# A change to a kernel

A Trainium2 kernel in raw Bass. Each change is traced through the code before it is run; then its result is given, and at the end why.

## The inputs

From the reference program:

~~~python
D_MODEL = 1024
BATCH = 1
SEQ = 512
DEPTH = 1
GRID_W = 64
CTX_LEN = 256
GLA_HEADS = 4
GLA_DK = 64
GLA_DV = 128
GLA_KEY = GLA_HEADS * GLA_DK
GLA_VAL = GLA_HEADS * GLA_DV
GLA_RANK = 16
GLA_CHUNK = 64
GATE_NORMALIZER = 16.0
POOL_WINDOWS = (2, 4, 8, 16)
POOL_GROUPS = 4
POOL_CH = 128
POOL_WIDTH = POOL_GROUPS * POOL_CH
N_BRANCHES = 2
N_EXPERTS = 16
D_EXPERT = 1024
EC_CAPACITY = 2
EPS = 1e-6
CTX_COLS = (GLA_KEY, GLA_VAL, GLA_RANK, GLA_RANK)
N_CTX_COLS = GLA_KEY + GLA_VAL + 2 * GLA_RANK
ALL_COLS = (N_CTX_COLS, GLA_KEY, GLA_VAL, POOL_WIDTH, N_BRANCHES * D_MODEL)
D_IN = N_CTX_COLS + GLA_KEY + GLA_VAL + POOL_WIDTH + N_BRANCHES * D_MODEL
DEPTH_2 = 2
HEAD_DIM = 64
ROPE_THETA = 10000.0
NORM_EPS = 1e-6
QUERY_BLOCK = 128
N_MEM = 256
SWA_HEADS = 8
SWA_KV_HEADS = 2
SWA_WINDOW = 128
NSA_HEADS = 8
NSA_KV_GROUPS = 2
NSA_CMP_BLOCK = 32
NSA_CMP_STRIDE = 16
NSA_SEL_BLOCK = 64
NSA_N_SEL = 16
NSA_WINDOW = 512
NSA_FORCE_BONUS = 1e4
MLA_HEADS = 8
N_BRANCH = 3
def setup_inputs(seed=0):
    out = dict(first_inputs(seed))
    for name, value in second_inputs(seed + 1).items():
        if name != "x":
            out[name + "_2"] = value
    return out
def setup_inputs(seed=0):
    import zlib
    import numpy as np
    out = dict(_drawn_inputs(seed))
    spreads = {}
    factors = {'ctx': 2.72,
     'c_ctx': 3.761,
     'norm1_g': 6.382,
     'norm2_g': 7.023,
     'b_decay': 6.935,
     'gla_norm_g': 8.0,
     'swa_sinks_2': 5.187,
     'nsa_pe_k_2': 8.0,
     'nsa_pe_v_2': 2.712,
     'mla_q_norm_2': 4.65,
     'mla_kv_norm_2': 2.802,
     'norm_xattn_2': 3.425}
    for name, (base, spread) in spreads.items():
        noise = np.random.default_rng([zlib.crc32(name.encode()), seed]).standard_normal(out[name].shape)
        drawn = base * np.exp(spread * noise) if base else spread * noise
        out[name] = jnp.asarray(drawn.astype(out[name].dtype))
    for name, factor in factors.items():
        out[name] = (out[name] * factor).astype(out[name].dtype)
    return out
~~~

## The kernel

This version passes the check below. Parts that the changes do not touch are left out, as marked.

~~~python
from contextlib import ExitStack
import concourse.bass as bass
from concourse import mybir
import numpy as np
F32 = mybir.dt.float32
I32 = mybir.dt.int32
U32 = mybir.dt.uint32
ALU = mybir.AluOpType
ACT = mybir.ActivationFunctionType
AX = mybir.AxisListType
P = 128
T, D, CTX, MEM = 512, 1024, 256, 256
KD, TT = D // P, T // P
DKH, DV, CHUNK = 64, 128, 64
WINDOWS = (2, 4, 8, 16)
ROWS, COLS = T // 64, 64
E, CAP, FE = 16, 2 * T // 16, 1024
# ... lines 18 to 23 stand in the diff
EPS = 1e-6
MASKED = -1e30
# ... lines 26 to 35 left out
def numbered(stages):
    first, n = {}, 0
    for name, count in stages:
        first[name] = n
        n += count
    return first, n
ONE, N_ONE = numbered([
    ("rms_x", 1), ("rms_c", 1), ("ada", 1), ("adaT", 1), ("pool", 4), ("k", 4), ("r", 2), ("q", 2), ("v", 2),
    ("poolw", 4), ("zk", 24), ("kv", 22), ("s", 16), ("rms_o", 4), ("merge", 32), ("out", 8),
# ... lines 45 to 55 stand in the diff
LAST_DOWN = max(t for t in range(8) if (LAY["down"] + t) % BANKS == 0)
def rope_order(n):
# ... lines 58 to 63 left out
def columns(parts):
    at, n = {}, 0
    for name, width in parts:
# ... lines 67 to 74 stand in the diff
PR1, N_PR1 = columns([("ada_b", 48), ("g1", 8), ("g2", 8), ("b_decay", 4), ("gn", 1), ("pool_scale", 4),
                      ("gf", 8), ("gfinal", 8), ("wup", 512), ("wrouter", 128), ("poolw", 512), ("c2", 16)])
PR2, N_PR2 = columns([("norm_mix", 8), ("norm_x", 8), ("norm_mem", 8), ("norm_ffn", 8), ("qn", 3), ("kvn", 2),
                      ("sinks", 8), ("pek", 32), ("pev", 32), ("w2k", P), ("w2v", P)])
def constants():
    c = np.zeros((P, N_CST), np.float32)
    r = np.arange(P)
    def put(arr, at, name, v):
        o, w = at[name]
        arr[:, o:o + w] = v
# ... lines 85 to 88 left out
    perm = np.zeros((P, P), np.float32)
    for m in range(P):
        perm[(m // 64) * 64 + (m % 64 + 32) % 64, m] = 1.0
    put(c, CST, "perm", perm)
    perm = np.zeros((P, P), np.float32)
    for m in range(64, 96):
        perm[64 + (m - 64 + 16) % 32, m] = 1.0
# ... lines 96 to 103 stand in the diff
    put(c, CST, "freqM", np.where((r >= 64) & (r < 96), f[r % 16], 0.0)[:, None])
    put(c, CST, "sign", np.where(r % 64 < 32, -1.0, 1.0)[:, None])
    put(c, CST, "signM", np.where(r % 32 < 16, -1.0, 1.0)[:, None])
    put(c, CST, "eps", EPS)
    c1 = np.zeros((P, N_CS1), np.float32)
    same = (r[:, None] // CHUNK) == (r[None, :] // CHUNK)
# ... lines 110 to 125 left out
def two_blocks(nc, stream, xT_d, ctxT_d, memT_d, pos_d, cst_d, cs1_d, cse_d, inv_d, pr1_d, pr2_d, out_d):
    ctx = ExitStack()
    with ctx:
        def sb(name, shape, dt=F32):
            return ctx.enter_context(nc.sbuf_tensor(name, shape, dt))
        def sem(name):
            return ctx.enter_context(nc.semaphore(name))
# ... lines 133 to 135 left out
        cst = sb("cst", [P, N_CST])
# ... lines 137 to 142 left out
        bank = ctx.enter_context(nc.psum_tensor("bank", [P, 8, 512], F32))
        ARENA = 28096
        arena = sb("arena", [P, ARENA])
        where = [0]
        def carve(n, dims=None, **sizes):
            a = arena[:, where[0]:where[0] + n]
            where[0] += n
            assert where[0] <= ARENA, where[0]
            return a.rearrange(dims, **sizes) if dims else a
# ... lines 152 to 185 left out
        where[0] = moe_from
# ... lines 187 to 195 left out
        rows = carve(4 * T, "p (a t) -> p a t", a=4)
# ... lines 197 to 201 left out
        where[0] = 0
        cosT, sinT, cosM, sinM = [carve(T) for _ in range(4)]
        pr2 = carve(N_PR2)
        Q = carve(4096, "p (m t) -> p m t", m=8)
        K = carve(4096, "p (m t) -> p m t", m=8)
        V = carve(2048)
        vtok = V[:, 0:TT * 408].rearrange("p (m n) -> p m n", m=TT)
# ... lines 209 to 226 stand in the diff
        hm = Q[:, 4:8, :].rearrange("p k t -> p (k t)").rearrange("p (k t) -> p k t", k=KD)
        mem = lat[:, 0:4, :].rearrange("p k t -> p (k t)").rearrange("p (k t) -> p k t", k=KD)
        def c_(name):
            o, w = CST[name]
            return cst[:, o:o + w]
# ... lines 232 to 234 left out
        def p2(name, i=None):
            o, w = PR2[name]
            return pr2[:, o:o + w] if i is None else pr2[:, o + i:o + i + 1]
# ... lines 238 to 241 left out
        slot_read = sem("slot_read")
# ... lines 243 to 251 left out
        made2, taken2 = sem("made2"), sem("taken2")
# ... lines 253 to 280 left out
        a_turned, aT_ready = sem("a_turned"), sem("aT_ready")
# ... lines 282 to 290 stand in the diff
        kheads_made = sem("kheads_made")
        out_sem = sem("out_sem")
        out_ready = sem("out_ready")
        class Numbers:
            def __init__(self, first, made_sem, taken_sem, base):
                self.first, self.made_sem, self.taken_sem, self.base = first, made_sem, taken_sem, base
            def no(self, name, t=0):
                return self.first[name] + t
            def bank(self, n):
                return bank[:, BANK0 + n % BANKS, :]
            def wait_made(self, eng, n):
                eng.wait_ge(self.made_sem, self.base + n + 1)
            def wait_taken(self, eng, n):
# ... lines 304 to 356 stand in the diff
            def wait_free(s):
# ... lines 358 to 373 left out
        def _(pe):
# ... lines 375 to 399 left out
            def mm(out, lhsT, rhs, start, stop, loose=False, free=True):
                ins = pe.matmul(out, lhsT, rhs, start=start, stop=stop, skip_group_check=loose)
                if W.owed and free and not stop:
                    ins.then_inc(slot_read, W.owed)
                    W.owed = 0
                return ins
# ... lines 406 to 476 left out
            def values(n, m):
# ... lines 478 to 646 left out
            for pair in range(E // 2):
# ... lines 648 to 661 left out
                for half in range(2):
                    pe.wait_ge(a_ready, pair * 2 + (half + 1))
# ... lines 664 to 676 left out
            for l in range(LAYERS):
                N[0] = Numbers(LAY, made2, taken2, l * N_LAY)
                no = N[0].no
                ub = l * N_UNITS
                sq0 = l * SQ_LAYER + SQ_ONE
                def rope(name, n_tiles, rhs, nk, perm, raw, m=P, normed=None):
                    for i, (what, j) in enumerate(rope_order(n_tiles)):
                        if what == "raw":
                            gemm(no(name, i), rhs, nk, normed=normed if i == 0 else None)
                        else:
                            b = begin(no(name, i))
                            N[0].wait_taken(pe, no(name, rope_order(n_tiles).index(("raw", j))))
# ... lines 689 to 737 stand in the diff
                        gemm(no(f"merge{b_no}", 2 * t + 1), lambda k: OT[:, k, :], 4)
                pe.wait_ge(x_made, l * KD + LAST_DOWN + 1)
                rms_sum(no("rms_mix"), sq0, KD)
# ... lines 741 to 749 left out
                for i in range(2):
                    b = begin(no("cmp", i))
                    pe.wait_ge(blocks_made, l * 2 + i + 1)
                    for j in range(32):
                        ins = mm(b[:, 0:NCMP], W.tile(), cmpb[:, j, :], j == 0, j == 31)
                    ins.then_inc(made2, 1)
# ... lines 756 to 764 stand in the diff
                for j in range(5):
# ... lines 766 to 771 left out
                mm(b, c_("permM"), lat[:, 5, :], True, True).then_inc(made2, 1)
# ... lines 773 to 781 left out
                N[0].wait_taken(pe, no("merge2", 15))
# ... lines 783 to 812 left out
        def _(act):
# ... lines 814 to 897 left out
            def take_xs(pair):
                for half in range(2):
                    act.wait_ge(xs_made, 2 * pair + half + 1)
                    act.activation(xsT[:, pair % 2, 4 * half:4 * half + 4, :].rearrange("p k c -> p (k c)"),
                                   bank[:, half, :], ACT.Copy).then_inc(xs_taken, 1)
            take_xs(0)
            for pair in range(E // 2):
                for half in range(2):
                    act.wait_ge(gate_made, pair * 2 + (half + 1))
                    act.activation(sg[:, half, :], bank[:, half, :], ACT.Silu).then_inc(silu_made, 1)
                if pair < E // 2 - 1:
                    take_xs(pair + 1)
                for half in range(2):
                    act.wait_ge(a_turned, pair * 2 + (half + 1))
                    act.activation(aT[:, 4 * half:4 * half + 4, :].rearrange("p k c -> p (k c)"),
                                   bank[:, 4 + half, :], ACT.Copy).then_inc(aT_ready, 1)
# ... lines 914 to 917 left out
            for l in range(LAYERS):
                N = Numbers(LAY, made2, taken2, l * N_LAY)
                no = N.no
                ub = l * N_UNITS
# ... lines 922 to 956 stand in the diff
                inv_root(N, no("rms_mix"), 0, D)
                N.wait_taken(act, no("v", 3))
                act.activation(sgate, vtok[:, :, 384:408], ACT.Sigmoid).then_inc(sgate_made, 1)
# ... lines 960 to 969 stand in the diff
                squares(lambda k: lat[:, k, :], 3, sq0 + 8, ready=lambda k: N.wait_taken(act, no("lat", k)))
# ... lines 971 to 986 left out
                squares(lambda k: x[:, k, :], KD, sq0 + 29, ready=lambda k: N.wait_taken(act, no("xo", k)))
# ... lines 988 to 994 left out
            act.activation(rstd[:, 0, :], rstd[:, 0, :], ACT.Exp, scale=-0.5).then_inc(rstd_made, 1)
# ... lines 996 to 1000 left out
        def _(pool):
# ... lines 1002 to 1005 left out
            for g, w in enumerate(WINDOWS):
                pool.wait_ge(pool_in, g + 1)
                u = pu[g].rearrange("p (r c) -> p r c", r=ROWS)
                src, at, lo = u, 0, 0
                s = 1
                lo, hi = 0, 80
                while s < w:
                    dst = pa[at][:, 0:640].rearrange("p (r c) -> p r c", r=ROWS)
# ... lines 1014 to 1017 left out
                    src, at, s = dst, 1 - at, 2 * s
                base = [pa[i].rearrange("p (r c) -> p r c", c=80)[:, :, 0:64] for i in range(2)]
                if at == 1:
# ... lines 1021 to 1023 left out
                    src = keep
# ... lines 1025 to 1028 left out
                src, at, s, lo, hi = base[0], 1, 1, 0, 24
                while s < w:
                    dst = base[at]
# ... lines 1032 to 1035 left out
                    src, at, s = dst, 1 - at, 2 * s
# ... lines 1037 to 1041 left out
        def _(dve):
# ... lines 1043 to 1045 left out
            def take(N, n, out, src=None, m=P, width=512):
                N.wait_made(dve, n)
                dve.tensor_copy(out, N.bank(n)[0:m, 0:width] if src is None else src).then_inc(N.taken_sem, 1)
# ... lines 1049 to 1181 left out
            def merge(N, name, t, i, first, gate_no):
# ... lines 1183 to 1187 left out
                half = sig[:, (i // 2) % 2, :]
# ... lines 1189 to 1251 left out
            take(N, n1("slotT"), slot_tok,
                 src=N.bank(n1("slotT"))[:, 0:TT * E].rearrange("p (m e) -> p m e", m=TT))
# ... lines 1254 to 1293 left out
            def spread(pair):
                for t in range(8):
                    dve.wait_ge(spread_made, 8 * pair + t + 1)
                    dve.scalar_tensor_tensor(out=x[:, t, :], in0=bank[:, 4 + t % 2, :], scalar=mods[:, 40 + t, 0:1],
                                             in1=x[:, t, :], op0=ALU.mult, op1=ALU.add).then_inc(spread_taken, 1)
            for pair in range(E // 2):
                if pair:
                    choose(pair - 1)
                for half in range(2):
                    dve.wait_ge(up_made, pair * 2 + (half + 1))
                    dve.wait_ge(silu_made, pair * 2 + (half + 1))
# ... lines 1305 to 1310 left out
                for half in range(2):
                    dve.wait_ge(y_made, pair * 2 + (half + 1))
# ... lines 1313 to 1318 left out
            norm(lambda k: x[:, k, :], lambda k: x[:, k, :], lambda k: p1("gf", k), 0, KD, inc=x_made)
# ... lines 1320 to 1325 stand in the diff
                ub = l * N_UNITS
                rs = l * R_LAYER + R_ONE
                def rope(name, n_tiles, raw, out, cos_, sin_, scaled, factor):
                    order = rope_order(n_tiles)
                    for i, (what, j) in enumerate(order):
# ... lines 1331 to 1333 left out
                        if what == "raw":
                            dve.tensor_scalar(raw(j), N.bank(n), factor if j < scaled else 1.0, None, ALU.mult
                                              ).then_inc(taken2, 1)
                            dr()
                            dve.tensor_tensor(rope1[:, j % 2, :], raw(j), cos_, ALU.mult)
                        else:
                            dve.tensor_tensor(rope2, N.bank(n), sin_, ALU.mult)
                            dr()
# ... lines 1342 to 1422 stand in the diff
                     lambda j: (Q[:, j, :] if j < 4 else K[:, 0, :]), cosT, sinT, 4, HD ** -0.5)
                for m in range(TT):
                    take(N, no("v", m), vtok[:, m, :], width=408)
# ... lines 1426 to 1434 left out
                def blocks(i, name):
                    src = K[:, 2 + i, :]
                    win = bass.AP(tensor=src.tensor, offset=src.offset, ap=[list(src.ap[0]), [1, 32], [16, NCMP]])
                    dve.tensor_tensor(cmpb, win, p2(name).rearrange("p (j o) -> p j o", o=1)
                                      .to_broadcast([P, 32, NCMP]), ALU.add).then_inc(blocks_made, 1)
                blocks(0, "pek")
                rope("b_fm", 6, lambda j: (Q[:, j, :] if j < 4 else K[:, j - 4, :]),
# ... lines 1442 to 1449 stand in the diff
                for j in range(5):
                    take(N, no("lat", j), lat[:, j, :])
# ... lines 1452 to 1462 left out
                dve.tensor_tensor(lat[:, 5, :], rope1[:, 0, :], rope2, ALU.add).then_inc(taken2, 1)
# ... lines 1464 to 1493 left out
                    dve.tensor_scalar(Q[:, j, :], N.bank(no("xq", j)), P ** -0.5, None, ALU.mult).then_inc(taken2, 1)
# ... lines 1495 to 1510 left out
def weight_stream(w):
    stream = np.zeros((SLOTS, P, SLOT * P), np.float32)
    at = [0]
    def put(block, tiles=1):
        s, c = divmod(at[0], SLOT)
        stream[s, 0:block.shape[0], c * P:c * P + block.shape[1]] = block
        at[0] += tiles
    def fm(m, c0, k=KD, width=P):
        for i in range(k):
            put(m[P * i:P * i + P, c0:c0 + width])
# ... lines 1521 to 1526 left out
        at[0] = slots * SLOT
# ... lines 1528 to 1557 left out
        for half, name in ((0, "w_gate_e"), (0, "w_up_e"), (1, "w_gate_e"), (1, "w_up_e"),
                           (0, "w_down_e"), (1, "w_down_e")):
# ... lines 1560 to 1562 left out
    for l in range(LAYERS):
# ... lines 1564 to 1566 left out
        def head_pairs(c0):
# ... lines 1568 to 1576 stand in the diff
        merge(0, "w_br_a_2")
        fm(win, 1280)
        fm(win, 1408)
# ... lines 1580 to 1593 left out
        for hh in range(HEADS):
            fm(w["mla_w_q_b_2"][l], MLA_D * hh, 3, MLA_D)
        for hh in range(HEADS):
# ... lines 1597 to 1619 left out
def small_weights(w):
    p1 = np.zeros((P, N_PR1), np.float32)
    def put(arr, at, name, v):
        o, n = at[name]
        arr[:, o:o + n] = v
# ... lines 1625 to 1635 left out
    p2 = np.zeros((LAYERS, P, N_PR2), np.float32)
# ... lines 1637 to 1647 left out
def kernel(**inputs):
# ... lines 1649 to 1652 left out
    p1, p2 = small_weights(w)
# ... lines 1654 to 1661 left out
    args = [nc.dram_tensor(name, a.shape, mybir.dt.from_np(a.dtype), kind="ExternalInput").ap()
            for name, a in arrays.items()]
    args.append(nc.dram_tensor("outT", (P, KD, T), F32, kind="ExternalOutput").ap())
# ... lines 1665 to 1667 left out
~~~

## The check

Each version is built for the chip and then run in the instruction-level simulator with its race detector on. The run must end, and the outputs must be finite and agree with the reference within bounds. A version can fail by a data race, a semaphore race, a deadlock, NaN or inf, wrong values, a read of memory that it has not written, or a refusal by the build. The simulator fills memory that was never written with NaN and refuses most reads of bytes that still belong to an earlier tile.

## Change 1, to the kernel above

~~~diff
--- before.py
+++ after.py
@@ -18,6 +18,7 @@
 LAYERS = 2
 HEADS, HD = 8, 64
 NCMP = (T - 32) // 16 + 1
+CB = 32
 FF = 2816
 NFF = FF // P
 MLA_D, MLA_R, MLA_C = 96, 384, 256
@@ -45,11 +46,11 @@
     ("rms_2", 1), ("h2k", 8), ("logits", 1), ("affT", 1), ("slotT", 1),
     ("rms_f", 1)])
 LAY, N_LAY = numbered([
-    ("rms_mix", 1), ("a_fm", 10), ("v", 4), ("ot0", 4), ("merge0", 16),
-    ("kcvc", 2), ("b_fm", 12), ("cmp", 4), ("ot1", 4), ("merge1", 16),
+    ("rms_mix", 1), ("a_fm", 10), ("v", 4), ("merge0", 16),
+    ("kcvc", 2), ("b_fm", 12), ("cmp", 4), ("merge1", 16),
     ("lat", 5), ("rms_q", 1), ("rms_kv", 1), ("kr", 2), ("q_fm", 16), ("k_fm", 8), ("v_mla", 4),
-    ("ot2", 4), ("rms_m", 1), ("merge2", 16), ("out", 8),
-    ("rms_x", 1), ("xk", 4), ("xv", 2), ("xq", 4), ("ot3", 4), ("xo", 8),
+    ("rms_m", 1), ("merge2", 16), ("out", 8),
+    ("rms_x", 1), ("xk", 4), ("xv", 2), ("xq", 4), ("xo", 8),
     ("rms_f", 1), ("gu", 2 * NFF), ("down", 8)])
 BANKS = 3
 BANK0 = 5
@@ -67,8 +68,8 @@
         at[name] = (n, width)
         n += width
     return at, n
-CST, N_CST = columns([("ident", P), ("ones", P), ("causal", P), ("recent", P), ("perm", P), ("permM", P),
-                      ("cmp_add", TT * NCMP), ("cmp_mul", TT * NCMP), ("freq", 1), ("freqM", 1),
+CST, N_CST = columns([("ident", P), ("ones", P), ("recent", P), ("causal", P), ("perm", P), ("permM", P),
+                      ("cmp_add", TT * CB), ("freq", 1), ("freqM", 1),
                       ("sign", 1), ("signM", 1), ("eps", 1)])
 CS1, N_CS1 = columns([("maskf", P), ("maskb", P), ("scan", 768)])
 CSE, N_CSE = columns([("iota", CAP), ("cidx", 1), ("pairsel", 8 * P)])
@@ -96,8 +97,9 @@
     put(c, CST, "permM", perm)
     t = np.arange(T).reshape(TT, P)
     ok = (16 * np.arange(NCMP)[None, None, :] + 31) <= t[:, :, None]
-    put(c, CST, "cmp_add", np.where(ok, 0.0, MASKED).transpose(1, 0, 2).reshape(P, -1))
-    put(c, CST, "cmp_mul", ok.astype(np.float32).transpose(1, 0, 2).reshape(P, -1))
+    add = np.full((TT, P, CB), MASKED / 10, np.float32)
+    add[:, :, 0:NCMP] = np.where(ok, 0.0, MASKED)
+    put(c, CST, "cmp_add", add.transpose(1, 0, 2).reshape(P, -1))
     f = (np.float32(10000.0) ** (-np.arange(32, dtype=np.float32) / np.float32(32))).astype(np.float32)
     put(c, CST, "freq", f[r % 32][:, None])
     f = (np.float32(10000.0) ** (-np.arange(16, dtype=np.float32) / np.float32(16))).astype(np.float32)
@@ -209,18 +211,19 @@
         vmla = V.rearrange("p (m n) -> p m n", m=TT)
         lat = carve(3072, "p (m t) -> p m t", m=6)
         OT = carve(2048, "p (m t) -> p m t", m=4)
-        otok = carve(1024, "p (b n) -> p b n", b=2)
-        probs = carve(3 * T, "p (b n) -> p b n", b=3)
-        probsT = carve(3 * T, "p (b n) -> p b n", b=3)
+        probs = carve(3 * 2 * T, "p (b g n) -> p b g n", b=3, g=2)
+        probsT = carve(2 * 2 * T, "p (b g n) -> p b g n", b=2, g=2)
         rope1 = carve(2 * T, "p (b n) -> p b n", b=2)
         rope2 = carve(T)
         sgate = carve(TT * 24, "p (m n) -> p m n", m=TT)
         cmpb = carve(32 * NCMP, "p (j c) -> p j c", j=32)
-        cmp1 = carve(4 * 32, "p (b n) -> p b n", b=4)
+        cmp_hid = carve(CB)
+        cmp_hid4 = carve(4 * CB, "p (t c) -> p t c", t=4)
+        kcmp = carve(CB)
         vcmp = carve(P)
-        small = carve(6 * 8, "p (a n) -> p a n", a=6)
-        nmax, nbias, den, esink, rden, coef = [small[:, i, :] for i in range(6)]
-        nsink = carve(8)
+        nbias = carve(4 * 8, "p (b n) -> p b n", b=4)
+        den = carve(4 * 8, "p (b n) -> p b n", b=4)
+        rden = carve(4 * 8, "p (b n) -> p b n", b=4)
         tables = arena[:, 0:4 * T]
         tables_early = h[:, 0:4, :].rearrange("p k t -> p (k t)")
         act_ff = arena[:, N_PR2 + 4 * T:N_PR2 + 4 * T + NFF * T].rearrange("p (f t) -> p f t", f=NFF)
@@ -282,9 +285,9 @@
         x_made = sem("x_made")
         ang_made, sin_made = sem("ang_made"), sem("sin_made")
         layer_done = sem("layer_done")
-        scored, biased, exped, cmp_masked = sem("scored"), sem("biased"), sem("exped"), sem("cmp_masked")
-        turned, turned_out, pv_made, o_taken = sem("turned"), sem("turned_out"), sem("pv_made"), sem("o_taken")
-        tok_done = sem("tok_done")
+        scored, biased, exped, scaled = sem("scored"), sem("biased"), sem("exped"), sem("scaled")
+        turned, turned_out, pv_made, o_out = sem("turned"), sem("turned_out"), sem("pv_made"), sem("o_out")
+        stat_made = sem("stat_made")
         sgate_made = sem("sgate_made")
         blocks_made, cmp_silu = sem("blocks_made"), sem("cmp_silu")
         lat_normed = sem("lat_normed")
@@ -304,53 +307,56 @@
                 eng.wait_ge(self.taken_sem, self.base + n + 1)
         def units():
             out = []
+            def pair(sec, qt, nk, kind, qk, values, outs, first=True, final=True, sink=None, gate=None, end=False):
+                nb = nk // P
+                pv = [(outs[i][0], outs[i][1], values[i][b], (0, P), i, slice(P * b, P * b + P),
+                       first and b == 0, final and b == nb - 1) for b in range(nb) for i in range(2)]
+                out.append(dict(sec=sec, qt=qt, nk=nk, nb=nb, kind=kind, sink=sink, gate=gate, end=end,
+                                s=[(i, slice(0, nk), q, k) for i, (q, k) in enumerate(qk)], pv=pv))
+            half = [slice(64 * g, 64 * g + 64) for g in range(2)]
             for qt in range(TT):
-                for hh in range(HEADS):
-                    g, t = hh // 4, hh % 4
-                    r = slice(64 * g, 64 * g + 64)
-                    k0 = max(0, qt - 1)
-                    out.append(dict(sec=0, qt=qt, h=hh, q=Q[r, t, P * qt:P * qt + P], k=K[r, 0, P * k0:P * (qt + 1)],
-                                    nk=P * (qt + 1 - k0), kind="window",
-                                    v=[vtok[:, j, 0:P] for j in range(k0, qt + 1)], vc=64 * g, sink=hh,
-                                    gate=None, first=True, col=64 * hh, last=hh == HEADS - 1))
+                now = slice(P * qt, P * qt + P)
+                k0 = max(0, qt - 1)
+                for t in range(4):
+                    pair(0, qt, P * (qt + 1 - k0), "window",
+                         [(Q[r, t, now], K[r, 0, P * k0:P * (qt + 1)]) for r in half],
+                         [[vtok[:, j, r] for j in range(k0, qt + 1)] for r in half],
+                         [(r, slice(P * t, P * t + P)) for r in half], sink=t, end=t == 3)
             for qt in range(TT):
-                for branch in range(3):
-                    for hh in range(HEADS):
-                        g, t = hh // 4, hh % 4
-                        r = slice(64 * g, 64 * g + 64)
-                        u = dict(sec=1, qt=qt, h=hh, sink=None, gate=(qt, 3 * hh + branch),
-                                 first=branch == 0, col=64 * hh, last=branch == 2 and hh == HEADS - 1)
-                        if branch == 0:
-                            u.update(q=Q[r, t, P * qt:P * qt + P], k=cmp1[r, 2, 0:NCMP], nk=NCMP, kind="cmp",
-                                     v=[vcmp[0:NCMP, :]], vc=64 * g)
-                        else:
-                            u.update(q=Q[r, 4 + t, P * qt:P * qt + P], k=K[r, branch - 1, 0:P * (qt + 1)],
-                                     nk=P * (qt + 1), kind="causal", vc=64 * g,
-                                     v=[vtok[:, j, P * branch:P * branch + P] for j in range(qt + 1)])
-                        out.append(u)
+                now = slice(P * qt, P * qt + P)
+                out.append(dict(sec=1, qt=qt, nk=4 * CB, nb=1, kind="cmp", sink=None, gate=0, end=False,
+                                s=[(g, slice(CB * t, CB * t + CB), Q[half[g], t, now], kcmp[half[g], :])
+                                   for t in range(4) for g in range(2)],
+                                pv=[(half[g], slice(P * t, P * t + P), vcmp[CB * t:CB * t + CB, half[g]],
+                                     (CB * t, CB * t + CB), g, slice(0, P), True, False)
+                                    for t in range(4) for g in range(2)]))
+                for t in range(4):
+                    for branch in (1, 2):
+                        pair(1, qt, P * (qt + 1), "causal",
+                             [(Q[r, 4 + t, now], K[r, branch - 1, 0:P * (qt + 1)]) for r in half],
+                             [[vtok[:, j, P * branch + r.start:P * branch + r.stop] for j in range(qt + 1)] for r in half],
+                             [(r, slice(P * t, P * t + P)) for r in half], first=False, final=branch == 2,
+                             gate=(3 * t + branch, 3 * (t + 4) + branch), end=t == 3 and branch == 2)
             for qt in range(TT):
-                for hh in range(HEADS):
-                    out.append(dict(sec=2, qt=qt, h=hh, q=Q[0:MLA_D, hh, P * qt:P * qt + P],
-                                    k=K[0:MLA_D, hh, 0:P * (qt + 1)], nk=P * (qt + 1),
-                                    kind="causal", v=[vmla[:, j, P * (hh // 2):P * (hh // 2) + P] for j in range(qt + 1)],
-                                    vc=64 * (hh % 2),
-                                    sink=None, gate=None, first=True, col=64 * hh, last=hh == HEADS - 1))
+                now = slice(P * qt, P * qt + P)
+                for t in range(4):
+                    pair(2, qt, P * (qt + 1), "causal",
+                         [(Q[0:MLA_D, hh, now], K[0:MLA_D, hh, 0:P * (qt + 1)]) for hh in (2 * t, 2 * t + 1)],
+                         [[vmla[:, j, 64 * hh:64 * hh + 64] for j in range(qt + 1)] for hh in (2 * t, 2 * t + 1)],
+                         [(r, slice(P * t, P * t + P)) for r in half], end=t == 3)
             for qt in range(TT):
-                for hh in range(4):
-                    out.append(dict(sec=3, qt=qt, h=hh, q=Q[:, hh, P * qt:P * qt + P], k=K[:, hh, 0:MEM], nk=MEM,
-                                    kind="full",
-                                    v=[vmla[:, j, P * hh:P * hh + P] for j in range(2)], vc=0,
-                                    sink=None, gate=None, first=True, col=P * hh, last=hh == 3))
+                now = slice(P * qt, P * qt + P)
+                for t in range(2):
+                    pair(3, qt, MEM, "full", [(Q[:, hh, now], K[:, hh, 0:MEM]) for hh in (2 * t, 2 * t + 1)],
+                         [[vmla[:, j, P * hh:P * hh + P] for j in range(2)] for hh in (2 * t, 2 * t + 1)],
+                         [(slice(0, P), slice(P * hh, P * hh + P)) for hh in (2 * t, 2 * t + 1)], end=t == 1)
             for i, u in enumerate(out):
                 u["n"] = i
-                u["nb"] = -(-u["nk"] // P)
-                u["w"] = 128 if u["sec"] == 3 else 64
+                u["og"] = 4 * u["sec"] + u["qt"]
             return out
         UNITS = units()
         N_UNITS = len(UNITS)
         SECTION = [[u for u in UNITS if u["sec"] == s] for s in range(4)]
-        N_CMPU = sum(u["kind"] == "cmp" for u in UNITS)
-        cmp_no = {u["n"]: i for i, u in enumerate(u for u in UNITS if u["kind"] == "cmp")}
         block = ctx.enter_context(nc.Block())
         @block.sync
         def _(sp):
@@ -689,49 +695,38 @@
                             mm(b[0:m, :], c_(perm)[0:m, 0:m], raw(j)[0:m], True, True).then_inc(made2, 1)
                 def attend(sec):
                     us = SECTION[sec]
-                    first = us[0]["n"]
-                    for s in range(len(us) + 5):
+                    for s in range(len(us) + 3):
                         if s < len(us):
                             u = us[s]
-                            n = u["n"]
-                            if s >= 3:
-                                pe.wait_ge(exped, ub + n - 2)
-                            mm(bank[:, n % 3, 0:u["nk"]], u["q"], u["k"], True, True).then_inc(scored, 1)
+                            n = ub + u["n"]
+                            if n >= 2:
+                                pe.wait_ge(exped, n - 1)
+                            for side, cols, q, k in u["s"]:
+                                ins = mm(bank[:, 2 * (n % 2) + side, cols], q, k, True, True, loose=True)
+                            ins.then_inc(scored, 1)
                         if 2 <= s <= len(us) + 1:
                             u = us[s - 2]
-                            n = u["n"]
-                            pe.wait_ge(exped, ub + n + 1)
-                            if u["kind"] == "cmp":
-                                pe.wait_ge(cmp_masked, l * N_CMPU + cmp_no[n] + 1)
-                            if s - 2 >= 2:
-                                pe.wait_ge(turned_out, ub + n - 1)
-                            for b in range(u["nb"]):
-                                w = min(P, u["nk"] - P * b)
-                                ins = pe.transpose(bank[0:w, 3 + n % 2, P * b:P * b + P],
-                                                   probs[:, n % 3, P * b:P * b + w], c_("ident"))
+                            n = ub + u["n"]
+                            pe.wait_ge(scaled, n + 1)
+                            if n >= 1:
+                                pe.wait_ge(turned_out, n)
+                            for side in range(2):
+                                for b in range(u["nb"]):
+                                    ins = pe.transpose(bank[:, 4 + side, P * b:P * b + P],
+                                                       probs[:, n % 3, side, P * b:P * b + P], c_("ident"))
                             ins.then_inc(turned, 1)
-                        if 4 <= s <= len(us) + 3:
-                            u = us[s - 4]
-                            n = u["n"]
-                            pe.wait_ge(turned_out, ub + n + 1)
-                            if s - 4 >= 2:
-                                pe.wait_ge(o_taken, ub + n - 1)
-                            for b in range(u["nb"]):
-                                w = min(P, u["nk"] - P * b)
-                                ins = mm(bank[:, 5 + n % 2, 0:P],
-                                         probsT[0:w, n % 3, P * b:P * b + P], u["v"][b], b == 0, b == u["nb"] - 1)
+                        if s >= 3:
+                            u = us[s - 3]
+                            n = ub + u["n"]
+                            og = l * 16 + u["og"]
+                            pe.wait_ge(turned_out, n + 1)
+                            if og >= 2:
+                                pe.wait_ge(o_out, og - 1)
+                            for part, cols, v, rows, side, block_, start, stop in u["pv"]:
+                                ins = mm(bank[part, 6 + og % 2, cols], v,
+                                         probsT[rows[0]:rows[1], n % 2, side, block_], start, stop, loose=True)
                             ins.then_inc(pv_made, 1)
-                        if s >= 5 and us[s - 5]["last"]:
-                            qt = us[s - 5]["qt"]
-                            n = no(f"ot{sec}", qt)
-                            if qt >= 1:
-                                N[0].wait_taken(pe, n - 1)
-                            b = bank[:, 7, :]
-                            pe.wait_ge(tok_done, l * 16 + 4 * sec + qt + 1)
-                            for k in range(4):
-                                ins = pe.transpose(b[:, P * k:P * k + P], otok[:, qt % 2, P * k:P * k + P], c_("ident"))
-                            ins.then_inc(made2, 1)
-                    N[0].wait_taken(pe, no(f"ot{sec}", 3))
+                    pe.wait_ge(o_out, l * 16 + 4 * sec + 4)
                 def merge(b_no):
                     for t in range(8):
                         gemm(no(f"merge{b_no}", 2 * t), xh, KD)
@@ -756,9 +751,9 @@
                     W.done()
                 pe.wait_ge(cmp_silu, l * 2 + 2)
                 b = begin(no("cmp", 2))
-                mm(b[:, 0:NCMP], p2("w2k"), cmp1[:, 0, 0:NCMP], True, True).then_inc(made2, 1)
+                mm(b[:, 0:CB], p2("w2k"), cmp_hid, True, True).then_inc(made2, 1)
                 b = begin(no("cmp", 3))
-                mm(b[0:NCMP, 0:P], cmp1[:, 1, 0:NCMP], p2("w2v"), True, True).then_inc(made2, 1)
+                mm(b[:, 0:P], cmp_hid4.rearrange("p t c -> p (t c)"), p2("w2v"), True, True).then_inc(made2, 1)
                 N[0].wait_taken(pe, no("cmp", 3))
                 attend(1)
                 merge(1)
@@ -922,35 +917,38 @@
                 sq0 = l * SQ_LAYER + SQ_ONE
                 def attend(sec):
                     us = SECTION[sec]
-                    for s in range(len(us) + 5):
+                    for s in range(len(us) + 3):
                         if s < len(us):
                             u = us[s]
-                            n = u["n"]
-                            act.wait_ge(biased, ub + n + 1)
-                            if s >= 3:
-                                act.wait_ge(turned, ub + n - 2)
-                            if u["sink"] is not None:
-                                act.activation(esink[:, n % 8:n % 8 + 1], p2("sinks", u["sink"]), ACT.Exp,
-                                               bias=nbias[:, n % 8:n % 8 + 1])
-                            act.activation(probs[:, n % 3, 0:u["nk"]], bank[:, n % 3, 0:u["nk"]], ACT.Exp,
-                                           bias=nbias[:, n % 8:n % 8 + 1],
-                                           accum_out=den[:, n % 8:n % 8 + 1]).then_inc(exped, 1)
-                        if 2 <= s <= len(us) + 1:
-                            u = us[s - 2]
-                            n = u["n"]
-                            act.wait_ge(turned, ub + n + 1)
-                            if s - 2 >= 3:
-                                act.wait_ge(pv_made, ub + n - 2)
-                            w = min(P, u["nk"])
-                            act.activation(probsT[0:w, n % 3, 0:P * u["nb"]], bank[0:w, 3 + n % 2, 0:P * u["nb"]],
-                                           ACT.Copy).then_inc(turned_out, 1)
-                        if s >= 5 and us[s - 5]["last"]:
-                            qt = us[s - 5]["qt"]
-                            n = no(f"ot{sec}", qt)
-                            N.wait_made(act, n)
+                            n = ub + u["n"]
+                            act.wait_ge(biased, n + 1)
+                            if u["kind"] == "cmp":
+                                p = probs[:, n % 3, :, 0:4 * CB]
+                                act.activation(p, p, ACT.Exp).then_inc(exped, 1)
+                            else:
+                                if n >= 3:
+                                    act.wait_ge(turned, n - 2)
+                                w = u["nk"] + (u["sink"] is not None)
+                                for side in range(2):
+                                    ins = act.activation(probs[:, n % 3, side, 0:w], bank[:, 2 * (n % 2) + side, 0:w],
+                                                         ACT.Exp, bias=nbias[:, n % 4, side:side + 1],
+                                                         accum_out=den[:, n % 4, side:side + 1])
+                                ins.then_inc(exped, 1)
+                        if 1 <= s <= len(us):
+                            u = us[s - 1]
+                            n = ub + u["n"]
+                            act.wait_ge(turned, n + 1)
+                            if n >= 2:
+                                act.wait_ge(pv_made, n - 1)
+                            act.activation(probsT[:, n % 2, :, 0:P * u["nb"]], bank[:, 4:6, 0:P * u["nb"]], ACT.Copy
+                                           ).then_inc(turned_out, 1)
+                        if s >= 3 and us[s - 3]["end"]:
+                            u = us[s - 3]
+                            qt = u["qt"]
+                            act.wait_ge(pv_made, ub + u["n"] + 1)
                             act.activation(OT[:, :, P * qt:P * qt + P],
-                                           bank[:, 7, :].rearrange("p (k t) -> p k t", k=4), ACT.Copy
-                                           ).then_inc(taken2, 1)
+                                           bank[:, 6 + u["og"] % 2, :].rearrange("p (k t) -> p k t", k=4), ACT.Copy
+                                           ).then_inc(o_out, 1)
                 act.wait_ge(x_made, l * KD + 1)
                 act.dma_start(pr2, pr2_d[l]).then_inc(loaded_pr2, 16)
                 squares(lambda k: x[:, k, :], KD, sq0, ready=lambda k: act.wait_ge(x_made, l * KD + k + 1))
@@ -960,10 +958,13 @@
                 attend(0)
                 gates(N, "merge0", 8, ACT.Sigmoid, 0)
                 N.wait_taken(act, no("b_fm", 11))
+                hidden = (cmp_hid[:, 0:NCMP], cmp_hid4[:, :, 0:NCMP])
                 for i in range(2):
                     N.wait_made(act, no("cmp", i))
-                    act.activation(cmp1[:, i, 0:NCMP], N.bank(no("cmp", i))[:, 0:NCMP], ACT.Silu
-                                   ).then_inc(taken2, 1)
+                    src = N.bank(no("cmp", i))[:, 0:NCMP]
+                    if i == 1:
+                        src = src.rearrange("p (t c) -> p t c", t=1).to_broadcast([P, 4, NCMP])
+                    act.activation(hidden[i], src, ACT.Silu).then_inc(taken2, 1)
                     act.drain().then_inc(cmp_silu, 1)
                 attend(1)
                 gates(N, "merge1", 8, ACT.Sigmoid, 0)
@@ -1320,6 +1321,7 @@
             dr()
             dve.tensor_copy(tables, tables_early)
             dr()
+            stats = [0]
             for l in range(LAYERS):
                 N = Numbers(LAY, made2, taken2, l * N_LAY)
                 no = N.no
@@ -1342,81 +1344,77 @@
                             dve.tensor_tensor(out(j), rope1[:, j % 2, :], rope2, ALU.add).then_inc(taken2, 1)
                 def attend(sec):
                     us = SECTION[sec]
-                    c8 = lambda u: slice(u["n"] % 8, u["n"] % 8 + 1)
-                    for s in range(len(us) + 4):
-                        now = us[s] if s < len(us) else None
-                        if now:
-                            n, nk = now["n"], now["nk"]
-                            S = bank[:, n % 3, :]
-                            if now["kind"] != "full":
-                                dve.wait_ge(scored, ub + n + 1)
-                            if now["kind"] in ("causal", "window"):
-                                dve.tensor_tensor(S[:, nk - P:nk], S[:, nk - P:nk], c_("causal"), ALU.add)
-                                if now["kind"] == "window" and nk > P:
-                                    dve.tensor_tensor(S[:, 0:P], S[:, 0:P], c_("recent"), ALU.add)
-                            if now["kind"] == "cmp":
-                                o = NCMP * now["qt"]
-                                dve.tensor_tensor(S[:, 0:nk], S[:, 0:nk], c_("cmp_add")[:, o:o + NCMP], ALU.add)
-                        two = us[s - 2] if 2 <= s <= len(us) + 1 else None
-                        if two:
-                            d8 = c8(two)
-                            if two["sink"] is not None or two["kind"] == "cmp":
-                                dve.wait_ge(exped, ub + two["n"] + 1)
-                            if two["sink"] is not None:
-                                dve.tensor_tensor(den[:, d8], den[:, d8], esink[:, d8], ALU.add)
-                            if two["kind"] == "cmp":
-                                dve.tensor_scalar(den[:, d8], den[:, d8], 1e-30, None, ALU.max)
-                        dr()
-                        if now:
-                            if now["kind"] == "full":
-                                dve.wait_ge(scored, ub + n + 1)
-                            if now["sink"] is None:
-                                dve.tensor_reduce(nbias[:, c8(now)], S[:, 0:nk], AX.X, ALU.max, negate=True
+                    def told(ins):
+                        ins.then_inc(stat_made, 1)
+                        stats[0] += 1
+                        dve.wait_ge(stat_made, stats[0])
+                    for s in range(len(us) + 1):
+                        if s < len(us):
+                            u = us[s]
+                            n, nk = ub + u["n"], u["nk"]
+                            S = bank[:, 2 * (n % 2):2 * (n % 2) + 2, :]
+                            dve.wait_ge(scored, n + 1)
+                            if u["kind"] == "cmp":
+                                if n >= 3:
+                                    dve.wait_ge(turned, n - 2)
+                                o = CB * u["qt"]
+                                S4 = S[:, :, 0:nk].rearrange("p g (t c) -> p g t c", t=4)
+                                dve.tensor_tensor(S4, S4, c_("cmp_add")[:, o:o + CB]
+                                                  .rearrange("p (g t c) -> p g t c", g=1, t=1)
+                                                  .to_broadcast([P, 2, 4, CB]), ALU.add)
+                                dr()
+                                nb8 = nbias[:, n % 4, :].rearrange("p (g t) -> p g t", g=2)
+                                told(dve.tensor_reduce(nb8, S4, AX.X, ALU.max, negate=True))
+                                dve.tensor_tensor(probs[:, n % 3, :, 0:nk].rearrange("p g (t c) -> p g t c", t=4), S4,
+                                                  nb8.rearrange("p g (t c) -> p g t c", c=1).to_broadcast([P, 2, 4, CB]),
+                                                  ALU.add).then_inc(biased, 1)
+                            else:
+                                w = nk
+                                if u["kind"] == "window":
+                                    o = CST["causal"][0] + P - nk
+                                    dve.tensor_tensor(S[:, :, 0:nk], S[:, :, 0:nk],
+                                                      cst[:, o:o + nk].rearrange("p (g c) -> p g c", g=1)
+                                                      .to_broadcast([P, 2, nk]), ALU.add)
+                                elif u["kind"] == "causal":
+                                    dve.tensor_tensor(S[:, :, nk - P:nk], S[:, :, nk - P:nk],
+                                                      c_("causal").rearrange("p (g c) -> p g c", g=1)
+                                                      .to_broadcast([P, 2, P]), ALU.add)
+                                if u["sink"] is not None:
+                                    w = nk + 1
+                                    dve.tensor_copy(S[:, :, nk:w], p2("sinks").rearrange("p (g t) -> p g t", g=2)
+                                                    [:, :, u["sink"]:u["sink"] + 1])
+                                if u["kind"] != "full":
+                                    dr()
+                                dve.tensor_reduce(nbias[:, n % 4, 0:2], S[:, :, 0:w], AX.X, ALU.max, negate=True
                                                   ).then_inc(biased, 1)
+                        if s >= 1:
+                            u = us[s - 1]
+                            n = ub + u["n"]
+                            dve.wait_ge(exped, n + 1)
+                            if u["kind"] == "cmp":
+                                p4 = probs[:, n % 3, :, 0:4 * CB].rearrange("p g (t c) -> p g t c", t=4)
+                                r8 = rden[:, n % 4, :].rearrange("p (g t) -> p g t", g=2)
+                                told(dve.tensor_reduce(den[:, n % 4, :].rearrange("p (g t) -> p g t", g=2), p4, AX.X, ALU.add))
+                                told(dve.reciprocal(rden[:, n % 4, :], den[:, n % 4, :]))
+                                told(dve.tensor_tensor(rden[:, n % 4, :], rden[:, n % 4, :],
+                                                       sgate[:, u["qt"], :].rearrange("p (h b) -> p h b", b=3)[:, :, 0],
+                                                       ALU.mult))
+                                dve.tensor_tensor(p4, p4, r8.rearrange("p g (t c) -> p g t c", c=1)
+                                                  .to_broadcast([P, 2, 4, CB]), ALU.mult).then_inc(scaled, 1)
                             else:
-                                dve.tensor_reduce(nmax[:, c8(now)], S[:, 0:nk], AX.X, ALU.max, negate=True)
-                                dr()
-                                dve.tensor_tensor(nbias[:, c8(now)], nmax[:, c8(now)],
-                                                  nsink[:, now["sink"]:now["sink"] + 1], ALU.min).then_inc(biased, 1)
-                        if two:
-                            if two["sink"] is None and two["kind"] != "cmp":
-                                dve.wait_ge(exped, ub + two["n"] + 1)
-                            dve.reciprocal(rden[:, d8], den[:, d8])
-                        if 3 <= s <= len(us) + 2 and us[s - 3]["gate"] is not None and not us[s - 3]["first"]:
-                            u = us[s - 3]
-                            dve.tensor_tensor(coef[:, c8(u)], rden[:, c8(u)],
-                                              sgate[:, u["gate"][0], u["gate"][1]:u["gate"][1] + 1], ALU.mult)
-                        if 1 <= s <= len(us) and us[s - 1]["kind"] == "cmp":
-                            u = us[s - 1]
-                            n, w, o = u["n"], u["nk"], NCMP * u["qt"]
-                            dve.wait_ge(exped, ub + n + 1)
-                            dve.tensor_tensor(probs[:, n % 3, 0:w], probs[:, n % 3, 0:w], c_("cmp_mul")[:, o:o + NCMP],
-                                              ALU.mult)
-                            dr().then_inc(cmp_masked, 1)
-                            dve.tensor_reduce(den[:, c8(u)], probs[:, n % 3, 0:w], AX.X, ALU.add)
-                            dr()
-                        if s >= 4:
-                            u = us[s - 4]
-                            n = u["n"]
-                            O = bank[:, 5 + n % 2, u["vc"]:u["vc"] + u["w"]]
-                            dst = otok[:, u["qt"] % 2, u["col"]:u["col"] + u["w"]]
-                            dve.wait_ge(pv_made, ub + n + 1)
-                            if u["first"] and u["h"] == 0 and u["qt"] >= 2:
-                                N.wait_made(dve, no(f"ot{sec}", u["qt"] - 2))
-                            if u["gate"] is None:
-                                ins = dve.tensor_scalar(dst, O, rden[:, c8(u)], None, ALU.mult)
-                            elif u["first"]:
-                                ins = dve.tensor_scalar(dst, O, rden[:, c8(u)],
-                                                        sgate[:, u["gate"][0], u["gate"][1]:u["gate"][1] + 1],
-                                                        ALU.mult, ALU.mult)
-                            else:
-                                ins = dve.scalar_tensor_tensor(out=dst, in0=O, scalar=coef[:, c8(u)], in1=dst,
-                                                               op0=ALU.mult, op1=ALU.add)
-                            ins.then_inc(o_taken, 1)
-                            if u["last"]:
-                                dr().then_inc(tok_done, 1)
+                                told(dve.reciprocal(rden[:, n % 4, 0:2], den[:, n % 4, 0:2]))
+                                for side in range(2):
+                                    p = probs[:, n % 3, side, 0:u["nk"]]
+                                    r = rden[:, n % 4, side:side + 1]
+                                    if u["gate"] is None:
+                                        ins = dve.tensor_scalar(p, p, r, None, ALU.mult)
+                                    else:
+                                        g = u["gate"][side]
+                                        ins = dve.tensor_scalar(p, p, r, sgate[:, u["qt"], g:g + 1], ALU.mult, ALU.mult)
+                                ins.then_inc(scaled, 1)
                 dve.wait_ge(loaded_pr2, l * 16 + 16)
-                dve.tensor_scalar(nsink, p2("sinks"), -1.0, None, ALU.mult)
+                dve.memset(cmp_hid, 0.0)
+                dve.memset(cmp_hid4, 0.0)
                 dve.wait_ge(rstd_made, rs + 1)
                 norm(lambda k: x[:, k, :], lambda k: h[:, k, :], lambda k: p2("norm_mix", k), 0, KD, inc=h_made)
                 rope("a_fm", 5, lambda j: (Q[:, j, :] if j < 4 else K[:, 0, :]),
@@ -1442,8 +1440,8 @@
                      lambda j: (Q[:, 4 + j, :] if j < 4 else K[:, j - 4, :]), cosT, sinT, 4, HD ** -0.5)
                 N.wait_made(dve, no("cmp", 0))
                 blocks(1, "pev")
-                take(N, no("cmp", 2), cmp1[:, 2, 0:NCMP], width=NCMP)
-                take(N, no("cmp", 3), vcmp[0:NCMP, :], m=NCMP, width=P)
+                take(N, no("cmp", 2), kcmp, width=CB)
+                take(N, no("cmp", 3), vcmp, width=P)
                 attend(1)
                 for t in range(8):
                     merge(N, "merge1", t, 2 * t, False, g0 + 8 + t + 1)
@@ -1568,9 +1566,12 @@
             for t in range(4):
                 fm(columns_of(win, [(c0 + 64 * t, c0 + 64 * t + 64), (c0 + 64 * t + 256, c0 + 64 * t + 320)]), 0)
         def merge(b, name):
+            branch = w[name][l]
+            if b < 2:
+                branch = branch.reshape(2, 4, HD, D).transpose(1, 0, 2, 3).reshape(4 * P, D)
             for t in range(8):
                 fm(win, 2744 + 1024 * b + P * t)
-                fm(w[name][l], P * t, 4)
+                fm(branch, P * t, 4)
         head_pairs(0)
         fm(win, 512)
         quads(columns_of(win, [(640, 768), (1664, 1792), (1920, 2048), (2048, 2072)]), KD)
~~~

### Trace

1. Hunks in order.
   - `CB = 32` is added. The `ot0..ot3` entries leave `LAY`, so `N_LAY` drops by 16.
   - `CST`: `recent` now precedes `causal`, `cmp_add` is padded to 32 per tile, `cmp_mul` goes.
   - Carves: `otok`, `cmp1`, `nmax`, `esink`, `coef`, `nsink` go. `probs` and `probsT` hold two sides; `cmp_hid`, `cmp_hid4`, `kcmp`, `vcmp` and rings of 4 for `nbias`, `den`, `rden` come.
   - Semaphores `scaled`, `o_out`, `stat_made` replace `cmp_masked`, `o_taken`, `tok_done`.
   - `units()` makes head pairs; the PV product writes a transposed output into banks 6 and 7.
   - PE, ACT and DVE `attend` are rewritten: scores in banks 0-3, transposes in 4-5, PV in 6-7.
   - The cmp matmuls, their Silu and their takes use 32 or 128 columns.
   - `merge` in the weight stream permutes rows for branches 0 and 1.

2. Space. `N_PR2` is 365. The carve runs 2048 + 365 + 4096 + 4096 + 2048 + 3072 + 2048 = 17773, then 3072 (`probs`), 2048 (`probsT`), 1024, 512, 96, 992, 32, 128, 32, 128, and 3·32. The end is 25933 words, under `ARENA = 28096`. That closes it.

3. Numbering. Gemm banks are 5, 6, 7 through `BANK0 + n % BANKS`. Removing 16 numbers shifts the rotation, but `LAST_DOWN` is recomputed from `LAY["down"]`. Attention now also writes bank 5 with transposes. Before `attend(1)` there is `N[0].wait_taken(pe, no("cmp", 3))`; the counterpart before `attend(0)` is left out. At the end PE waits `o_out` at `l * 16 + 4 * sec + 4`, and its last PV has waited the last `turned_out`, so banks 5-7 are free for `merge`.

4. Does the pipeline deadlock? Take PE at step s: score s waits `exped >= n - 1`, transpose s-2 waits `scaled`, PV s-3 waits `turned_out`.
   - First trips: scores 0 and 1 need nothing. DVE biases 0, ACT exponentiates 0, and ACT then waits `turned >= 1`, which PE gives at s=2 after score 2, whose wait is `exped >= 1`. DVE gives `scaled` for 0 in its trip 1 after biasing 1, which needs only score 1.
   - Middle trip: ACT copying unit n waits `pv_made >= n - 1`, that is unit n-2, issued at PE step n+1; transpose n is at step n+2.
   - Last: PE's loop has `len(us) + 3` trips, enough for PV s-3; ACT's end copy at s-3 fits the same range.
   The order is consistent, so no cycle.

5. Slot reuse. `probs[n % 3]` is rewritten after `turned >= n - 2`, meaning unit n-3 was transposed; the cmp branch makes that wait on DVE before its write. `nbias[n % 4]` for unit n-4 was consumed before DVE passed `exped` for it. Score bank pair `n % 2` is reused after unit n-2 was exponentiated. `probsT[n % 2]` is rewritten after PV n-2. Bank `6 + og % 2` is rewritten after `o_out >= og - 1`, so group og-2 has been copied. These close.

6. Same-engine reads on DVE. The Trainium skill (VectorE) warns that the pipeline flush does not make a read-after-write safe. Each small statistic that DVE itself reads back passes through `told`, which waits `stat_made`; mask adds and the sink copy are followed by `dr()` before the reduce. `rden` is read after `told(dve.reciprocal(...))`. Closed.

7. Unwritten bytes and the compressed mask. Column 31 of `cmp_hid` and each 32-block of `cmp_hid4` is memset to 0 at the layer start; `kcmp` and `vcmp` are taken at full 32 columns and 128 rows. For a row with no valid block, the pad value -1e29 beats -1e30, so the pad takes probability 1 and meets a zero row of `vcmp`: the output is 0, as required. The sink column `nk` is at most 256, inside the bank, and `den` includes it by `accum_out`. No NaN arises.

8. Head order. Sections 0 and 1 place head t in partitions 0-63 and head t+4 in 64-127 of `OT[:, t]`. `branch.reshape(2, 4, HD, D).transpose(1, 0, 2, 3)` gives rows t, g, HD: a match. Section 2 pairs heads 2t, 2t+1, the unpermuted order. The swapped constants give `recent` then `causal` for nk = 256, and `causal` alone for 128. Closed.

9. Accumulation flags, section 0. Entries of `pv` run `for b in range(nb) for i in range(2)` with start at `b == 0`. Sides write partitions 0-63 and 64-127, distinct quadrants. For t=1 the start clears bits of t=0's columns, but t=0 is already complete and data stays. Sections 0 and 2 are sound.

10. Section 3. Is the same order sound when outputs are `(slice(0, P), slice(P * hh, P * hh + P))`? Here nk = MEM = 256, nb = 2, and both sides cover all four quadrants of bank `6 + og % 2`. For t=0 the issue order is:
    - b=0, i=0: start, columns 0-127 overwritten, bits set.
    - b=0, i=1: start, columns 128-255. The Trainium skill (PSUM) states that a first-in-group matmul clears the written-bits over the whole 2 KiB bank on the quadrants it writes. The bits of columns 0-127 become clear.
    - b=1, i=0: start False, bits clear, so it overwrites columns 0-127 instead of adding.
    - b=1, i=1: accumulates correctly.
    Head 0 keeps only memory tokens 128-255. The same holds for head 2 at t=1, in every query tile and both layers. `loose=True` passes `skip_group_check`, so the group check is not what stops it.

11. Section 1 has the same question across units. The cmp unit issues eight matmuls with start True, stop False: t=0..3, each for g=0,1, at columns `P * t`. The start at t=1 clears the bits that t=0 set in the same quadrants, and so on; afterwards only columns 384-511 have bits set. The next unit, t=0 branch 1, has `first=False`, so start is False at b=0: it meets clear bits and overwrites the compressed result. Branch 2 then adds. Thus for t = 0, 1, 2 the compressed branch is lost; only t=3 (heads 3 and 7) keeps it. The values are finite, as the data is merely replaced.

12. Another hazard in those cmp matmuls: `vcmp[CB * t:CB * t + CB, ...]` has 32 contraction rows at partitions 32t, so consecutive t use different row tiles on one bank and quadrant. The skill says two such writes can collide on the chip and that queue order does not cover it. Whether the detector reports TensorE against itself cannot be seen from the code, so this stays possible only.

13. Weighing. The slot, semaphore, space and mask checks close where their lines are printed. Steps 10 and 11 are certain on every schedule: six of eight heads lose the compressed branch, and two of four cross-attention heads lose half their keys. The row-tile collision is a less certain alternative. The forecast is finite but wrong outputs.

Verdict before the run: it gives wrong values (chance of passing: 4 in 100).

### Result

The version failed with a data race.

~~~text
PsumBankConflict: PSUM bank conflict (core 0): PE WRITE(bank) and the earlier PE WRITE(bank) both use PSUM bank 6, partitions 0-31, and nothing orders them: the earlier instruction is PE instruction #2548 and engine PE is only synchronized with PE instructions through #2543. PSUM collision: two Tensor Engine matmuls from different row tiles (stationary operands at SBUF partitions 0 and 32, tiling mode 32x64) write the same PSUM bank quadrant (partitions 0-63 and 0-63) without ordering. The PE array runs different row tiles of one tiling mode concurrently; on trn2 this is NRT error 1004 (PSUM_COLLISION) at 4 or more fp32 columns per matmul and silently wrong sums at 1-2 columns.
Prior Instruction I-5237 :  PE Matmult out=[dt.float32@bank_set+3072:[[4096, 64], [1, 128]]] in=[dt.float32@arena_set+20845:[[28096, 32], [1, 128]], dt.float32@arena_set+25709:[[28096, 32], [1, 64]]] start_tensor_calc=True stop_tensor_calc=False tile_size=(32, 64) tile_position=(0, 0)  update:S[slot_read]+=4
Current Instruction I-5239 :  PE Matmult out=[dt.float32@bank_set+3200:[[4096, 64], [1, 128]]] in=[dt.float32@arena_set+919917:[[28096, 32], [1, 128]], dt.float32@arena_set+924781:[[28096, 32], [1, 64]]] start_tensor_calc=True stop_tensor_calc=False tile_size=(32, 64) tile_position=(32, 0) 
~~~

## Trying a fix

Step 12 found it. Instructions I-5237 and I-5239 are the cmp product at t=0 and t=1 for g=0: row tiles (0, 0) and (32, 0) in bank 6, partitions 0-63. A block-diagonal `vcmp` contracts all 128 rows. The flags of steps 10 and 11 are also mended.

~~~diff
--- before.py
+++ after.py
@@ -221,5 +221,5 @@
         cmp_hid4 = carve(4 * CB, "p (t c) -> p t c", t=4)
         kcmp = carve(CB)
-        vcmp = carve(P)
+        vcmp = carve(4 * P, "p (t n) -> p t n", t=4)
         nbias = carve(4 * 8, "p (b n) -> p b n", b=4)
         den = carve(4 * 8, "p (b n) -> p b n", b=4)
@@ -311,5 +311,5 @@
                 nb = nk // P
                 pv = [(outs[i][0], outs[i][1], values[i][b], (0, P), i, slice(P * b, P * b + P),
-                       first and b == 0, final and b == nb - 1) for b in range(nb) for i in range(2)]
+                       first and b == 0, final and b == nb - 1) for i in range(2) for b in range(nb)]
                 out.append(dict(sec=sec, qt=qt, nk=nk, nb=nb, kind=kind, sink=sink, gate=gate, end=end,
                                 s=[(i, slice(0, nk), q, k) for i, (q, k) in enumerate(qk)], pv=pv))
@@ -328,6 +328,6 @@
                                 s=[(g, slice(CB * t, CB * t + CB), Q[half[g], t, now], kcmp[half[g], :])
                                    for t in range(4) for g in range(2)],
-                                pv=[(half[g], slice(P * t, P * t + P), vcmp[CB * t:CB * t + CB, half[g]],
-                                     (CB * t, CB * t + CB), g, slice(0, P), True, False)
+                                pv=[(half[g], slice(P * t, P * t + P), vcmp[:, t, half[g]],
+                                     (0, P), g, slice(0, P), t == 0, False)
                                     for t in range(4) for g in range(2)]))
                 for t in range(4):
@@ -1416,4 +1416,5 @@
                 dve.memset(cmp_hid, 0.0)
                 dve.memset(cmp_hid4, 0.0)
+                dve.memset(vcmp, 0.0)
                 dve.wait_ge(rstd_made, rs + 1)
                 norm(lambda k: x[:, k, :], lambda k: h[:, k, :], lambda k: p2("norm_mix", k), 0, KD, inc=h_made)
@@ -1442,5 +1443,9 @@
                 blocks(1, "pev")
                 take(N, no("cmp", 2), kcmp, width=CB)
-                take(N, no("cmp", 3), vcmp, width=P)
+                N.wait_made(dve, no("cmp", 3))
+                for t in range(4):
+                    rows_t = slice(CB * t, CB * t + CB)
+                    ins = dve.tensor_copy(vcmp[rows_t, t, :], N.bank(no("cmp", 3))[rows_t, 0:P])
+                ins.then_inc(taken2, 1)
                 attend(1)
                 for t in range(8):
~~~

Every PV matmul now spans all row groups, so no two row tiles meet in a bank. Starting only at t=0 leaves later columns' bits clear until written and keeps them set for the two branches; side-outer order finishes each cross-attention head before the next start. The arena ends at 26317 of 28096 words, and `taken2` still rises once. The main risk is a race or bank conflict in sections 2 and 3, which the stopped run had not reached. Chance of passing: 80 in 100.

The patched version passed the check.

The run confirms that full-height contractions remove the row-tile conflict, and that sections 2 and 3 bring no race; the patched version was not run on a chip. The patch cures the fault and adds no wait. It gives up the 32-row contractions and 384 arena words. A wait between successive `t` in the cmp PV loop would also have served. The two flag hunks were not tested alone, so no run shows that either is needed; that rests on the zero-region rule of steps 10 and 11.

## Why change 1 failed

The rule comes from the Trainium skill's PSUM page: matmuls from different row tiles of one tiling mode must not write one bank quadrant without ordering, and software has to supply that ordering. Before the change each compressed unit had one contraction, over `vcmp[0:NCMP, :]` from partition 0, so only one row tile was in play.

A chip would be harmed: the skill reports measured error 1004 at four or more fp32 columns, and these matmuls have 128.

The trace in hindsight. Step 12 found the very pair of accesses, then left it "possible only" because it "cannot be seen from the code" whether TensorE is checked against itself. The PSUM page it cited needed no such view: queue order is not enough for two row tiles of one tiling mode that write one bank quadrant. The loop prints no wait between `t` and `t + 1`, so nothing orders the pair on any schedule. Step 13 then ranked it below faults that show only in the final values.

Steps 10 and 11 hold by the page's zero-region rule, though no run showed their wrong values, since the race stopped the first one. The patched version has neither fault. Its `pair` issues all `b` of one side before the other. In the cmp unit only `t == 0` starts, so later columns find clear bits and overwrite, and the branches then add.

The space sum of 25933 words recounts correctly. Step 1 misstates two details: the first two cmp matmuls and their Silu still cover `NCMP`, that is 31, columns per block, and `vcmp` was already carved before the change.

To carry over. When matmuls of one tiling mode take their contraction rows from different row tiles, as when a change slices them at multiples of 32 partitions, check whether they write one PSUM bank quadrant with no wait or explicit drain between them; TensorE issue order does not make that safe.
